# Two-layer hybrid retention and gated-linear-attention trunk with convolutional gated FFN

A Trainium2 kernel in Tile, and a series of changes to it. Each change is traced through the code, then its result is given.

The kernel runs two layers over 528 tokens, sixteen of them meta tokens, with activations stored transposed as eight tiles of 128 features. Weight blocks are loaded by `nc.sync` DMAs into `stage` tiles, split by ScalarE and VectorE into high and low fp16 halves in `unit` tiles of `wpool`, and multiplied, mostly by `product` as three matmuls per 128 rows, into fp32 PSUM. `mixer` computes four retention heads and four gated-linear-attention heads, `out_proj` and `ffn_down` end in two RMS norms each, and `last_down` produces the output rows by token tile. Python generators in `bg`, advanced by `tick`, interleave attention and norm work between the matmuls of the projections. Dependencies between instructions are tracked by Tile, and a pool slot passes to the next tile of its tag once every access to the earlier tile is done.

## The inputs

The reference program's inputs, by name, type and shape:

~~~text
x: float32 [1, 512, 1024]
meta_tokens: float32 [16, 1024]
pre_mix_norm: float32 [2, 1024]
w_in: float32 [2, 1024, 3600]
gla_gate_w2: float32 [2, 16, 256]
gla_gate_b: float32 [2, 256]
ret_norm_w: float32 [2, 512]
gla_norm_w: float32 [2, 512]
w_out: float32 [2, 1024, 1024]
post_mix_norm: float32 [2, 1024]
pre_ffn_norm: float32 [2, 1024]
ffn_up: float32 [2, 1024, 5632]
ffn_conv_w: float32 [2, 3, 5632]
ffn_conv_b: float32 [2, 5632]
ffn_down: float32 [2, 2816, 1024]
post_ffn_norm: float32 [2, 1024]
~~~

## The kernel

This version passes the check below.

~~~python
import math
from contextlib import ExitStack
import concourse.bass as bass
import concourse.tile as tile
from concourse import mybir
from concourse._compat import with_exitstack
F16 = mybir.dt.float16
F32 = mybir.dt.float32
U8 = mybir.dt.uint8
AF = mybir.ActivationFunctionType
ALU = mybir.AluOpType
P = 128
NMETA = 16
SEQ = 512
L = NMETA + SEQ
D = 1024
KD = D // P
DEPTH = 2
INW = 3600
DFF = 2816
KF = DFF // P
NH = 4
EPS = 1e-6
TAU = 16.0
ROPE_BASE = 10000.0
CHUNKS = [(0, 128), (128, 128), (256, 128), (384, 128), (512, 16)]
HALF = 256
SPLIT = 232
WN = max(272, L - SPLIT)
LEVELS = [1, 2, 4, 8, 16, 32, 64]
WX = [400, 272, 144, 16]
SX = 8.0
SW = 128.0
SA = 8.0
IXW = 1.0 / (SX * SW)
IW = 1.0 / SW
TICK = 2
PACED = 0
STAGES = 4
UNITS = 10
SLOTS = 41
AHEAD = 10
LEAD = 7
ULEAD = 5
MIX = (3, 7)
WARM = 20
IAW = 1.0 / (SA * SW)
C_RQ, C_RK, C_RV, C_RG, C_GQ, C_GK, C_GV, C_GR, C_GA = 0, 512, 1024, 1536, 2048, 2304, 2560, 3072, 3584
R_PRE, R_POST, R_PREF, R_POSTF, R_RET, R_GLA, R_GB = 0, 16, 32, 48, 64, 72, 80
NROW = 84
TILES = [("ga", 0)] + [(nm, h) for nm, n in (("gk", 2), ("gq", 2), ("gv", 4)) for h in range(n)]
TILES += [(nm, 2 * i + j) for i in range(2) for nm in ("rk", "rq", "rv") for j in range(2)]
TILES += [(nm, h) for nm in ("gr", "rg") for h in range(4)]
KPARTS = ((0, 8), (8, 8), (16, 6))
class Block:
    def __init__(self, kern, src, nk, c0, w):
        self.kern, self.src, self.nk, self.c0, self.w = kern, src, nk, c0, w
        self.unit = self.st = None
    def load(self):
        st = self.st = self.kern.stage.tile([P, self.nk, self.w], F32, tag="stage", name="st")
        self.kern.nc.sync.dma_start(st, self.src[:, self.c0 : self.c0 + self.w].rearrange("(k p) c -> p k c", p=P))
    def fetch(self):
        if self.unit is not None:
            return
        nc = self.kern.nc
        if self.st is None:
            self.load()
        st = self.st
        if self.w < 64:
            self.unit = self.kern.wpool.tile([P, self.nk, 2, self.w], F16, tag="unit", name="unit")
            u = self.unit.rearrange("p k i c -> p i k c")
        else:
            u = self.unit = self.kern.wpool.tile([P, 2, self.nk, self.w], F16, tag="unit", name="unit")
        nc.scalar.activation(u[:, 0], st, AF.Copy, scale=SW)
        nc.vector.scalar_tensor_tensor(out=u[:, 1], in0=st, scalar=SW, in1=u[:, 0], op0=ALU.mult, op1=ALU.subtract)
class Kern:
    def __init__(self, ctx, tc, a):
        self.tc, self.nc, self.a = tc, tc.nc, a
        nc = self.nc
        pool = lambda name, bufs, **kw: ctx.enter_context(tc.tile_pool(name=name, bufs=bufs, **kw))
        self.const = pool("const", 1)
        self.stage = pool("stage", STAGES)
        self.wpool = pool("wpool", UNITS)
        self.gen = pool("gen", SLOTS)
        self.small = pool("small", 4)
        self.pmm = pool("pmm", 3, space=bass.MemoryType.PSUM)
        self.pmx = pool("pmx", 5, space=bass.MemoryType.PSUM)
        self.bg = []
        self.rate = 1
    def spawn(self, gen):
        self.bg.append(gen)
    def tick(self, n=1):
        for _ in range(n):
            i = 0
            while i < len(self.bg):
                try:
                    if next(self.bg[i]) is None:
                        break
                    i += 1
                except StopIteration:
                    self.bg.pop(i)
    def finish(self, gen):
        if gen in self.bg:
            self.bg.remove(gen)
        for _ in gen:
            pass
    def drain(self):
        while self.bg:
            self.tick(TICK)
    def g(self, shape, dt=F32, name="g"):
        return self.gen.tile(shape, dt, tag="g", name=name)
    def sm(self, shape, name, dt=F32, bufs=None):
        return self.small.tile(shape, dt, tag=name, name=name, **({"bufs": bufs} if bufs else {}))
    def mm(self, shape, name="mm"):
        return self.pmm.tile(shape, F32, tag="mm", name=name)
    def mx(self, shape, name="mx"):
        return self.pmx.tile(shape, F32, tag="mx", name=name)
    def constants(self):
        nc, a, c = self.nc, self.a, self.const
        self.ident = c.tile([P, P], F32, name="ident")
        self.ones = c.tile([P, P], F32, name="ones")
        self.mhalf = c.tile([P, 8], F32, name="mhalf")
        self.par = c.tile([P, NROW], F32, name="par")
        self.pars = c.tile([P, 48], F32, name="pars")
        self.cvec = c.tile([P, 4 * 88], F32, name="cvec")
        nc.gpsimd.memset(self.ones, 1.0)
        nc.gpsimd.memset(self.mhalf, -0.5)
        nc.sync.dma_start(self.ident, a["c_ident"])
    def first_gains(self, r0):
        nc = self.nc
        pt = self.mx([P, 16], "ptc")
        nc.tensor.transpose(pt, r0[:16, :], self.ident[:16, :16])
        nc.vector.tensor_copy(self.par[:, 0:16], pt)
        nc.vector.tensor_scalar(out=self.pars[:, 0:16], in0=pt, scalar1=SX, scalar2=None, op0=ALU.mult)
    def gains(self):
        nc, a = self.nc, self.a
        rows = [self.g([P, P], F32, "rows") for i in range(5)]
        for nm, off in (("post_mix_norm", R_POST), ("pre_ffn_norm", R_PREF), ("post_ffn_norm", R_POSTF),
                        ("ret_norm_w", R_RET), ("gla_norm_w", R_GLA), ("gla_gate_b", R_GB)):
            n = 2 * a[nm].shape[1] // P
            nc.sync.dma_start(rows[0][off - 16 : off - 16 + n, :], a[nm].rearrange("l (t p) -> (l t) p", p=P))
        nc.sync.dma_start(rows[1][:88, :], a["ffn_conv_b"].rearrange("l (t p) -> (l t) p", p=P))
        cw = a["ffn_conv_w"].rearrange("l i (t p) -> (l i t) p", p=P)
        for i in range(3):
            nc.sync.dma_start(rows[2 + i][:88, :], cw[88 * i : 88 * (i + 1), :])
        yield
        pt = self.mx([P, 512], "ptc")
        n = NROW - 16
        nc.tensor.transpose(pt[:, :n], rows[0][:n, :], self.ident[:n, :n])
        for i in range(4):
            nc.tensor.transpose(pt[:, 96 + 88 * i : 96 + 88 * (i + 1)], rows[1 + i][:88, :], self.ident[:88, :88])
        nc.vector.tensor_copy(self.par[:, 16:], pt[:, :n])
        nc.vector.tensor_scalar(out=self.pars[:, 16:], in0=pt[:, :32], scalar1=SX, scalar2=None, op0=ALU.mult)
        nc.vector.tensor_copy(self.cvec, pt[:, 96 : 96 + 352])
        yield
    def mixer_constants(self):
        nc, a, c = self.nc, self.a, self.const
        self.mask = c.tile([P, len(LEVELS), 64], U8, name="mask")
        mf = self.g([P, len(LEVELS), 64], F32, "maskf")
        nc.sync.dma_start(mf, a["c_mask"].rearrange("p (l c) -> p l c", l=len(LEVELS)))
        nc.gpsimd.tensor_copy(out=self.mask, in_=mf)
        yield
    def tables(self):
        nc, a = self.nc, self.a
        self.cosT = self.g([P, L], F32, "cosT")
        self.sinT = self.g([P, L], F32, "sinT")
        self.dtab = [self.g([P, L], F32, "dtab") for _ in range(NH)]
        nc.sync.dma_start(self.cosT, a["c_cos"])
        nc.sync.dma_start(self.sinT, a["c_sin"])
        yield
        for h in range(NH):
            nc.sync.dma_start(self.dtab[h], a["c_decay"][:, h * L : (h + 1) * L])
        yield
    def rstd(self, ss, n, scale, eps, w=P):
        nc = self.nc
        t = self.sm([P, 8], "rs_t")
        r = self.sm([P, 8], "rs_r")
        nc.vector.tensor_scalar(out=t[:w, :n], in0=ss, scalar1=scale, scalar2=eps, op0=ALU.mult, op1=ALU.add)
        nc.gpsimd.tensor_tensor(out=r[:w, :n], in0=t[:w, :n], in1=self.mhalf[:w, :n], op=ALU.pow)
        return r
    def split(self, dst, src, n0, n1):
        self.nc.scalar.activation(dst[:, 0, n0:n1], src, AF.Copy)
        self.nc.vector.tensor_tensor(out=dst[:, 1, n0:n1], in0=src, in1=dst[:, 0, n0:n1], op=ALU.subtract)
    def token_rstd(self, acc, n0, n1, out):
        nc = self.nc
        n = n1 - n0
        nk = next(i for i in range(1, 9) if n % i == 0 and n // i <= P)
        w = n // nk
        st = self.mx([P, 8], "nst")
        for i in range(nk):
            nc.tensor.matmul(st[:w, i : i + 1], acc[:, i * w : (i + 1) * w], self.ones[:, :1], start=True, stop=True)
        r = self.rstd(st[:w, :nk], nk, 1.0 / D, EPS, w)
        yield
        bc = self.mx([P, WN], "nbc")
        for i in range(nk):
            dg = self.sm([P, P], "ndg")
            nc.vector.tensor_scalar(out=dg[:w, :w], in0=self.ident[:w, :w], scalar1=r[:w, i : i + 1], scalar2=None, op0=ALU.mult)
            nc.tensor.matmul(bc[:, i * w : (i + 1) * w], self.ones[:w, :], dg[:w, :w], start=True, stop=True)
        out.append(bc)
    def sumsq(self, acc, k, src, n, last):
        nc = self.nc
        if k == 0:
            nc.scalar.activation(acc[:, :n], src, AF.Square)
        else:
            sq = self.sm([P, WN], "sq", bufs=3)
            nc.scalar.activation(sq[:, :n], src, AF.Square)
            eng = nc.vector if last else nc.gpsimd
            eng.tensor_tensor(out=acc[:, :n], in0=acc[:, :n], in1=sq[:, :n], op=ALU.add)
    def norms(self, m, acc, xh, n0, n1, rpost, rpre):
        nc = self.nc
        n = n1 - n0
        yield
        out = []
        yield from self.token_rstd(acc, n0, n1, out)
        bc = out[0]
        acc2 = self.sm([P, WN], "acc", bufs=4)
        for k in range(KD):
            t = self.sm([P, WN], "tmp")
            nc.vector.scalar_tensor_tensor(out=t[:, :n], in0=m[k][:, n0:n1], scalar=self.par[:, rpost + k : rpost + k + 1],
                                           in1=bc[:, :n], op0=ALU.mult, op1=ALU.mult)
            nc.gpsimd.tensor_tensor(out=self.h[:, k, n0:n1], in0=self.h[:, k, n0:n1], in1=t[:, :n], op=ALU.add)
            self.sumsq(acc2, k, self.h[:, k, n0:n1], n, True)
            if k in (3, 6):
                yield
        yield
        yield from self.token_rstd(acc2, n0, n1, out)
        bc = out[1]
        for k in range(KD):
            t = self.sm([P, WN], "tmp")
            nc.vector.scalar_tensor_tensor(out=t[:, :n], in0=self.h[:, k, n0:n1], scalar=self.pars[:, rpre + k : rpre + k + 1],
                                           in1=bc[:, :n], op0=ALU.mult, op1=ALU.mult)
            self.split(xh[k], t[:, :n], n0, n1)
    def product(self, ps, units, rhs, n0, n1):
        nc = self.nc
        n = n1 - n0
        tot = len(units)
        for i, ((w, kk), x) in enumerate(zip(units, rhs)):
            nc.tensor.matmul(ps[:, :n], w[:, 0, kk, :], x[:, 0, n0:n1], start=i == 0, stop=False)
            nc.tensor.matmul(ps[:, :n], w[:, 0, kk, :], x[:, 1, n0:n1], start=False, stop=False)
            nc.tensor.matmul(ps[:, :n], w[:, 1, kk, :], x[:, 0, n0:n1], start=False, stop=i == tot - 1)
            if i % 8 == 7 and i + 1 < tot:
                self.tick(self.rate)
    def load_x(self):
        nc, a = self.nc, self.a
        self.xh = [self.g([P, 2, L], F16, "xh") for _ in range(KD)]
        self.h = self.const.tile([P, KD, L], F32, name="h")
        self.ss = self.const.tile([P, 10], F32, name="ss")
        nc.vector.memset(self.ss, 1.0)
        self.xs = []
        for t, (c0, w) in enumerate(CHUNKS):
            xt = [self.g([P, 512], F32, "xt") for _ in range(2)]
            for i in range(2):
                sl = slice(512 * i, 512 * (i + 1))
                if t == 0:
                    nc.sync.dma_start(xt[i][:NMETA, :], a["meta_tokens"][:, sl])
                    nc.sync.dma_start(xt[i][NMETA:, :], a["x"][0, : P - NMETA, sl])
                else:
                    nc.sync.dma_start(xt[i][:w, :], a["x"][0, c0 - NMETA : c0 - NMETA + w, sl])
            self.xs.append(xt)
            if t == 1:
                rows = self.g([P, P], F32, "rows")
                nc.sync.dma_start(rows[:16, :], a["pre_mix_norm"].rearrange("l (t p) -> (l t) p", p=P))
                for j in range(2):
                    self.blocks[j].load()
        for j in range(2, 4):
            self.blocks[j].load()
        return rows
    def start(self):
        nc = self.nc
        rows = self.load_x()
        first = self.const.tile([P, 8], F32, name="first")
        nc.scalar.activation(first, self.mhalf, AF.Square)
        wu = self.mx([P, P], "warm")
        for _ in range(WARM):
            nc.tensor.matmul(wu, self.ones, self.ones, start=True, stop=True)
        ys = [[self.g([P, 512], F32, "yt") for _ in range(2)] for _ in range(2)]
        for t in range(2):
            self.squares(t, ys[t])
        r = [self.row_rstd(t) for t in range(2)]
        self.first_gains(rows)
        self.blocks[0].fetch()
        for t in range(2):
            nc.scalar.activation(ys[t][0], self.xs[t][0], AF.Copy, scale=r[t][:, 0:1])
            nc.vector.tensor_scalar(out=ys[t][1], in0=self.xs[t][1], scalar1=r[t][:, 0:1], scalar2=None, op0=ALU.mult)
        self.blocks[1].fetch()
        for k in range(KD):
            self.first_part(k, ys, 0, 2, 0, HALF)
            if k in MIX:
                self.blocks[2 + MIX.index(k)].fetch()
    def squares(self, t, y):
        nc = self.nc
        w = CHUNKS[t][1]
        for i in range(2):
            x, acc = self.xs[t][i][:w], self.ss[:w, 2 * t + i : 2 * t + i + 1]
            if i:
                nc.vector.scalar_tensor_tensor(out=y[i][:w], in0=x, scalar=1.0, in1=x, op0=ALU.mult, op1=ALU.mult, accum_out=acc)
            else:
                nc.scalar.activation(y[i][:w], x, AF.Square, accum_out=acc)
    def row_rstd(self, t):
        s = self.sm([P, 1], "sst")
        self.nc.vector.tensor_tensor(out=s, in0=self.ss[:, 2 * t : 2 * t + 1], in1=self.ss[:, 2 * t + 1 : 2 * t + 2], op=ALU.add)
        return self.rstd(s, 1, 1.0 / D, EPS)
    def first_part(self, k, ys, t0, t1, n0, n1):
        nc = self.nc
        n = n1 - n0
        pt = self.mx([P, WN], "ptx")
        for t in range(t0, t1):
            c0, w = CHUNKS[t]
            nc.tensor.transpose(pt[:, c0 - n0 : c0 - n0 + w], ys[t - t0][k // 4][:w, k % 4 * P : (k % 4 + 1) * P], self.ident[:w, :w])
        gain = self.pars[:, R_PRE + k : R_PRE + k + 1]
        nc.scalar.activation(self.xh[k][:, 0, n0:n1], pt[:, :n], AF.Copy, scale=gain)
        nc.vector.scalar_tensor_tensor(out=self.xh[k][:, 1, n0:n1], in0=pt[:, :n], scalar=gain,
                                       in1=self.xh[k][:, 0, n0:n1], op0=ALU.mult, op1=ALU.subtract)
    def first_xh(self, t0, t1, n0, n1):
        nc = self.nc
        ys = []
        for t in range(t0, t1):
            w = CHUNKS[t][1]
            y = [self.g([P, 512], F32, "yt") for _ in range(2)]
            ys.append(y)
            self.squares(t, y)
            r = self.row_rstd(t)
            for i in range(2):
                nc.vector.tensor_scalar(out=y[i][:w], in0=self.xs[t][i][:w], scalar1=r[:w, 0:1], scalar2=None, op0=ALU.mult)
            yield
        for k in range(KD):
            self.first_part(k, ys, t0, t1, n0, n1)
            if k % 2:
                yield
    def raw_h(self):
        nc = self.nc
        for t0, t1, n0, n1 in [(0, 2, 0, HALF), (2, 5, HALF, L)]:
            for k in range(KD):
                if k % 4 == 0:
                    yield
                pt = self.mx([P, WN], "pth")
                for t in range(t0, t1):
                    c0, w = CHUNKS[t]
                    nc.tensor.transpose(pt[:, c0 - n0 : c0 - n0 + w], self.xs[t][k // 4][:w, k % 4 * P : (k % 4 + 1) * P], self.ident[:w, :w])
                nc.scalar.activation(self.h[:, k, n0:n1], pt[:, : n1 - n0], AF.Copy)
    def plan(self):
        a = self.a
        self.blocks, self.key = [], {}
        def add(key, *args):
            self.key[key] = len(self.blocks)
            self.blocks.append(Block(self, *args))
        cols = {"rk": C_RK, "rq": C_RQ, "rv": C_RV, "rg": C_RG, "gk": C_GK, "gq": C_GQ, "gv": C_GV, "gr": C_GR}
        for l in range(DEPTH):
            for nm, h in TILES:
                add((l, nm, h), a["w_in"][l], KD, *((C_GA, 16) if nm == "ga" else (cols[nm] + P * h, P)))
            for i in range(KD):
                add((l, "out", i), a["w_out"][l], KD, P * i, P)
            for i in range(KF):
                add((l, "upa", i), a["ffn_up"][l], KD, P * i, P)
                add((l, "upg", i), a["ffn_up"][l], KD, DFF + P * i, P)
            if l < DEPTH - 1:
                for i in range(KD):
                    for kk, nk in KPARTS:
                        add((l, "dn", i, kk), a["ffn_down"][l][kk * P : (kk + nk) * P], nk, P * i, P)
            else:
                for i in range(2):
                    for kk in range(0, KF, 2):
                        add((l, "dn", i, kk), a["ffn_down"][l][kk * P : (kk + 2) * P], 2, 512 * i, 512)
    def block(self, *key, ahead=AHEAD):
        i = self.key[key]
        for j in range(i, min(len(self.blocks), i + ahead)):
            self.blocks[j].fetch()
        return self.blocks[i].unit
    def project(self, u, evac, half, base=0):
        n0, n1 = ((base, SPLIT), (SPLIT, L))[half]
        ps = self.mm([P, WN], "pj")
        self.product(ps, [(u, k) for k in range(KD)], self.xh, n0, n1)
        evac(ps[:, : n1 - n0], n0, n1)
    def project_rank(self, u, out, half):
        nc = self.nc
        n0, n1 = ((0, SPLIT), (SPLIT, L))[half]
        ps = self.mm([P, WN], "pj")
        n = n1 - n0
        for k in range(KD):
            nc.tensor.matmul(ps[:32, :n], u[:, k, :, :], self.xh[k][:, 0, n0:n1], start=k == 0, stop=False)
            nc.tensor.matmul(ps[:16, :n], u[:, k, 0, :], self.xh[k][:, 1, n0:n1], start=False, stop=k == KD - 1)
        nc.scalar.activation(out[:, n0:n1], ps[:32, :n], AF.Copy, scale=IXW)
    def vt_evac(self, vt):
        return lambda ps, n0, n1: self.nc.scalar.activation(vt[:, n0:n1], ps, AF.Copy, scale=IXW)
    def v_natural(self, vt):
        nc = self.nc
        vn = self.g([P, 4, P], F32, "vn")
        vnt = self.sm([16, P], "vnt", bufs=6)
        pt = self.mx([P, 4, P], "ptv")
        pt2 = self.mx([P, P], "ptv2")
        for j in range(4):
            nc.tensor.transpose(pt[:, j, :], vt[:, j * P : (j + 1) * P], self.ident)
        nc.tensor.transpose(pt2[:16, :], vt[:, 512:528], self.ident)
        nc.scalar.activation(vn, pt, AF.Copy)
        nc.scalar.activation(vnt, pt2[:16, :], AF.Copy)
        return lambda j: vn[:, j, :] if j < 4 else vnt
    def head_out(self, blocks, vn, wcol, gate, slot, ret):
        nc = self.nc
        o = self.mx([P, 4, P], "o")
        o2 = self.mx([P, P], "o2")
        for i in range(5):
            wi = CHUNKS[i][1]
            dst = o[:, i, :] if i < 4 else o2[:wi, :]
            for j in range(i + 1):
                wj = CHUNKS[j][1]
                nc.tensor.matmul(dst, blocks(j, i)[:wj], vn(j), start=j == 0, stop=j == i)
        yield
        mv = self.sm([P, 5, 2], "mv")
        nc.gpsimd.memset(mv[:, 4, :], 1.0)
        for i in range(5):
            wi = CHUNKS[i][1]
            src = o[:, i, :] if i < 4 else o2[:wi, :]
            st = self.sm([P, 6], "bst", bufs=8)
            nc.vector.bn_stats(out=st[:wi], in_=src)
            nc.vector.bn_aggr(out=mv[:wi, i, :], in_=st[:wi])
        if ret:
            r = self.rstd(mv[:, :, 1], 5, 1.0, EPS)
        else:
            q = self.sm([P, 5], "ms")
            nc.vector.tensor_tensor(out=q, in0=mv[:, :, 0], in1=mv[:, :, 0], op=ALU.mult)
            nc.vector.tensor_tensor(out=q, in0=q, in1=mv[:, :, 1], op=ALU.add)
            r = self.rstd(q, 5, 1.0, EPS * 64.0)
        yield
        on = self.g([P, 4, P], F32, "on")
        ont = self.sm([16, P], "ont", bufs=8)
        onv = lambda i: on[:, i, :] if i < 4 else ont
        for i in range(5):
            wi = CHUNKS[i][1]
            src = o[:, i, :] if i < 4 else o2[:wi, :]
            if ret:
                nc.vector.tensor_scalar(out=onv(i), in0=src, scalar1=mv[:wi, i, 0:1], scalar2=r[:wi, i : i + 1],
                                        op0=ALU.subtract, op1=ALU.mult)
            else:
                nc.vector.tensor_scalar(out=onv(i), in0=src, scalar1=r[:wi, i : i + 1], scalar2=None, op0=ALU.mult)
        while gate[0] is None:
            yield "waits"
        merged = self.merged[slot] = self.g([P, 2, L], F16, "merged")
        for t0, t1, n0, n1 in [(0, 2, 0, HALF), (2, 5, HALF, L)]:
            yield
            pt = self.mx([P, WN], "pto")
            for t in range(t0, t1):
                c0, w = CHUNKS[t]
                nc.tensor.transpose(pt[:, c0 - n0 : c0 - n0 + w], onv(t), self.ident[:w, :w])
            t = self.sm([P, WN], "tmp")
            n = n1 - n0
            nc.vector.scalar_tensor_tensor(out=t[:, :n], in0=pt[:, :n], scalar=self.par[:, wcol : wcol + 1], in1=gate[0][:, n0:n1],
                                           op0=ALU.mult, op1=ALU.mult)
            self.split(merged, t[:, :n], n0, n1)
    def rope(self, ps, dst, n0, n1):
        nc = self.nc
        n = n1 - n0
        b = self.sm([P, WN], "tmp")
        nc.vector.tensor_tensor(out=dst[:, n0:n1], in0=ps, in1=self.cosT[:, n0:n1], op=ALU.mult)
        nc.scalar.activation(b[0:64, :n], ps[64:128], AF.Copy)
        nc.scalar.activation(b[64:128, :n], ps[0:64], AF.Copy)
        nc.vector.tensor_tensor(out=b[:, :n], in0=b[:, :n], in1=self.sinT[:, n0:n1], op=ALU.mult)
        nc.gpsimd.tensor_tensor(out=dst[:, n0:n1], in0=dst[:, n0:n1], in1=b[:, :n], op=ALU.add)
    def ret_scores(self, hd, kT, qT, res):
        nc = self.nc
        pa, pb, pc = self.g([P, L], F32, "pa"), self.g([P, 400], F32, "pb"), self.g([P, 432], F32, "pc")
        tiles = [pa, pb, pc[:, 0:272], pc[:, 272:416], pc[:, 416:432]]
        for j in range(5):
            c0, w = CHUNKS[j]
            for n0 in range(c0, L, 272):
                n1 = min(L, n0 + 272)
                ps = self.mx([P, WN], "rs")
                nc.tensor.matmul(ps[:w, : n1 - n0], kT[:, c0 : c0 + w], qT[:, n0:n1], start=True, stop=True)
                nc.vector.tensor_tensor(out=tiles[j][:w, n0 - c0 : n1 - c0], in0=ps[:w, : n1 - n0], in1=self.dtab[hd][:w, n0 - c0 : n1 - c0], op=ALU.mult)
            yield
        res["sc"] = lambda j, i: tiles[j][:, CHUNKS[i][0] - CHUNKS[j][0] : CHUNKS[i][0] - CHUNKS[j][0] + CHUNKS[i][1]]
    def gla_decay(self, l, gaT, pr, res):
        nc = self.nc
        col = R_GB + 2 * l + pr
        bias = self.par[:, col : col + 1]
        nb = self.g([P, L], F32, "nl")
        e = self.g([P, L], F32, "ne")
        for n0, n1 in ((0, SPLIT), (SPLIT, L)):
            z = self.mx([P, WN], "z")
            zz = z[:, : n1 - n0]
            nc.tensor.matmul(zz, self.w2[:, pr * P : (pr + 1) * P], gaT[:, n0:n1], start=True, stop=True)
            nc.scalar.activation(e[:, n0:n1], zz, AF.Abs, bias=bias)
            nc.vector.tensor_scalar(out=nb[:, n0:n1], in0=zz, scalar1=bias, scalar2=0.0, op0=ALU.add, op1=ALU.min)
        yield
        nc.scalar.activation(e, e, AF.Exp, scale=-1.0)
        nc.scalar.activation(e, e, AF.Ln, bias=1.0)
        nc.vector.tensor_tensor(out=nb, in0=nb, in1=e, op=ALU.subtract)
        yield
        a = res["a"] = self.g([P, L], F32, "a")
        nc.scalar.activation(a, nb, AF.Exp, scale=0.25 / TAU)
        nc.scalar.activation(a, a, AF.Square)
        nc.scalar.activation(a, a, AF.Square)
        yield
    def level_scores(self, li, x, dg, dt):
        nc = self.nc
        lv = LEVELS[li]
        v = lambda t: t.rearrange("p (b two l) -> p b two l", two=2, l=lv)
        pbs = [self.mx([P, 512], "lps") for _ in range(2)]
        for c in range(5 if lv <= 8 else 4):
            c0, w = CHUNKS[c]
            for i, j in ((0, 0), (0, 1), (1, 0)):
                for h in range(2):
                    hs = slice(64 * h, 64 * h + 64)
                    q = v(x[hs, j, c0 : c0 + w])[:, :, 1, :]
                    dst = pbs[h][:, 64 * c : 64 * c + 64] if c < 4 else pbs[h][:16, 256:264]
                    nc.tensor.matmul(dst, x[hs, i, c0 : c0 + w], q, start=(i, j) == (0, 0), stop=i == 1)
        for h in range(2):
            pb = pbs[h]
            ps, pst = pb[:, :256].rearrange("p (c t) -> p c t", c=4), pb[:16, 256:264]
            if lv == 64:
                nc.vector.copy_predicated(dg[h][:, :, 64:128], self.mask[:, li, None, :].to_broadcast([P, 4, 64]), ps)
            else:
                o4 = dg[h].rearrange("p c (b two l) -> p c b two l", two=2, l=lv)[:, :, :, 1, :]
                m4 = self.mask[:, li, None, :].rearrange("p o (b l) -> p o b l", l=lv).to_broadcast([P, 4, 64 // lv, lv])
                nc.vector.copy_predicated(o4, m4, ps.rearrange("p c (b l) -> p c b l", l=lv))
            if lv <= 8:
                o4 = dt[:, h].rearrange("p (b two l) -> p b two l", two=2, l=lv)[:, :, 1, :]
                m4 = self.mask[:16, li, :8].rearrange("p (b l) -> p b l", l=lv)
                nc.vector.copy_predicated(o4, m4, pst.rearrange("p (b l) -> p b l", l=lv))
    def gla_scores(self, kq, a, res):
        nc = self.nc
        kT, qT = kq[:, 0, :], kq[:, 1, :]
        dg = [self.g([P, 4, P], F32, "dg") for _ in range(2)]
        dt = self.sm([16, 2, 16], "dgt", bufs=2)
        idb = self.ident[:, None, :].to_broadcast([P, 4, P])
        for h in range(2):
            hs = slice(64 * h, 64 * h + 64)
            ps = self.mx([P, 4, P], "d0")
            for c in range(4):
                nc.tensor.matmul(ps[:, c, :], kT[hs, c * P : (c + 1) * P], qT[hs, c * P : (c + 1) * P], start=True, stop=True)
            nc.vector.tensor_tensor(out=dg[h], in0=ps, in1=idb, op=ALU.mult)
            ptl = self.mx([P, 16], "ptl")
            nc.tensor.matmul(ptl[:16, :], kT[hs, 512:528], qT[hs, 512:528], start=True, stop=True)
            nc.vector.tensor_tensor(out=dt[:, h], in0=ptl[:16], in1=self.ident[:16, :16], op=ALU.mult)
        yield
        nc.vector.tensor_tensor(out=qT, in0=qT, in1=a, op=ALU.mult)
        tots = self.g([P, L], F32, "tots")
        tot, toff = a, 0
        xs = {}
        for step in range(len(LEVELS) + 1):
            if step < len(LEVELS):
                lv = LEVELS[step]
                n = L if lv <= 8 else 512
                nb = n // (2 * lv)
                v = lambda t: t.rearrange("p (b two l) -> p b two l", two=2, l=lv)
                x = xs[step] = self.g([P, 2, n], F16, "lvx")
                k0 = v(kT[:, :n])
                p0, b0, t0, l0 = [list(d) for d in k0.ap]
                both = bass.AP(tensor=k0.tensor, offset=k0.offset, ap=[p0, b0, [L + lv, 2], l0])
                nc.scalar.activation(v(x[:, 0]), both, AF.Copy)
                nc.vector.tensor_tensor(out=v(x[:, 1]), in0=both, in1=v(x[:, 0]), op=ALU.subtract)
                t2 = tot[:, : n // lv].rearrange("p (b two) -> p b two", two=2)
                nc.gpsimd.tensor_tensor(out=k0[:, :, 0, :], in0=k0[:, :, 0, :], in1=t2[:, :, 1:2].to_broadcast([P, nb, lv]), op=ALU.mult)
                q1 = v(qT[:, :n])[:, :, 1, :]
                nc.vector.tensor_tensor(out=q1, in0=q1, in1=t2[:, :, 0:1].to_broadcast([P, nb, lv]), op=ALU.mult)
                tn = tots[:, toff : toff + nb]
                toff += nb
                nc.vector.tensor_tensor(out=tn, in0=t2[:, :, 0], in1=t2[:, :, 1], op=ALU.mult)
                tot = tn
            if step > 0:
                self.level_scores(step - 1, xs.pop(step - 1), dg, dt)
            yield
        kx = self.g([P, 2, 512], F16, "kx")
        self.split(kx, kT[:, :512], 0, 512)
        yield
        qa, qb = self.g([P, 400], F32, "qa"), self.g([P, 432], F32, "qb")
        qx = [qa, qb[:, 0:272], qb[:, 272:416], qb[:, 416:432]]
        for j in range(4):
            nq = min(P, WX[j])
            nc.gpsimd.tensor_copy(out=qx[j][:, :nq], in_=qT[:, P * (j + 1) : P * (j + 1) + nq])
        for j in (2, 1, 0):
            nc.vector.tensor_scalar(out=qx[j][:, P:], in0=qx[j + 1], scalar1=tot[:, j + 1 : j + 2], scalar2=None, op0=ALU.mult)
        qha, qhb = self.g([P, 2, 400], F16, "qha"), self.g([P, 2, 432], F16, "qhb")
        self.split(qha, qa, 0, 400)
        self.split(qhb, qb, 0, 432)
        qh = [qha, qhb[:, :, 0:272], qhb[:, :, 272:416], qhb[:, :, 416:432]]
        yield
        xs = [[], []]
        tl = [None, None]
        for j in range(4):
            pss = [self.mx([P, 400], "xps") for _ in range(2)]
            wj = WX[j]
            for a0, b0 in ((0, 0), (0, 1), (1, 0)):
                for h in range(2):
                    hs = slice(64 * h, 64 * h + 64)
                    nc.tensor.matmul(pss[h][:, :wj], kx[hs, a0, j * P : (j + 1) * P], qh[j][hs, b0, :], start=(a0, b0) == (0, 0), stop=a0 == 1)
            for h in range(2):
                if j < 2:
                    tl[h] = self.g([P, 400 if j == 0 else 432], F32, "xsc")
                t = tl[h][:, :wj] if j < 2 else tl[h][:, 272:416] if j == 2 else tl[h][:, 416:432]
                nc.scalar.activation(t, pss[h][:, :wj], AF.Copy)
                xs[h].append(t)
            yield
        def blocks(h):
            def f(j, i):
                if i == j:
                    return dg[h][:, j, :] if j < 4 else dt[:, h, :]
                b = P * (i - j - 1)
                return xs[h][j][:, b : b + CHUNKS[i][1]]
            return f
        res["sc"] = [blocks(0), blocks(1)]
    def mixer(self, l):
        nc = self.nc
        self.merged = [None] * KD
        gaT = self.g([32, L], F32, "gaT")
        self.w2 = self.g([32, 256], F32, "w2")
        for i in range(2):
            nc.sync.dma_start(self.w2[16 * i : 16 * (i + 1), :], self.a["gla_gate_w2"][l])
        out, vnat, gates = {}, {}, {("gr", h): [None] for h in range(4)} | {("rg", h): [None] for h in range(4)}
        def evac(nm, h):
            def f(ps, n0, n1):
                if (nm, h) not in out:
                    out[nm, h] = self.g([P, L], F32, nm)
                    if base and nm in ("rq", "gr", "rg"):
                        nc.gpsimd.memset(out[nm, h][:, :base], 0.0)
                t = out[nm, h]
                if nm in ("rk", "rq"):
                    self.rope(ps, t, n0, n1)
                else:
                    nc.scalar.activation(t[:, n0:n1], ps, AF.Silu if nm in gates_n else AF.Copy, scale=IXW)
            return f
        base = 0 if l < DEPTH - 1 else 14
        gates_n = ("gr", "rg")
        kq = [self.gen.tile([P, 2, L], F32, tag="kq", name="kq", bufs=2) for _ in range(2)]
        for pr in range(2):
            out["gk", pr], out["gq", pr] = kq[pr][:, 0, :], kq[pr][:, 1, :]
            if base:
                nc.gpsimd.memset(kq[pr][:, 1, :base], 0.0)
        def gla(pr):
            res = {}
            yield from self.gla_decay(l, gaT, pr, res)
            yield from self.gla_scores(kq[pr], res["a"], res)
            for h in range(2):
                hd = 2 * pr + h
                while ("gv", hd) not in vnat:
                    yield "waits"
                yield from self.head_out(res["sc"][h], vnat["gv", hd], R_GLA + 4 * l + hd, gates["gr", hd], 4 + hd, False)
        def ret(hd):
            res = {}
            yield from self.ret_scores(hd, out["rk", hd], out["rq", hd], res)
            while ("rv", hd) not in vnat:
                yield "waits"
            yield from self.head_out(res["sc"], vnat["rv", hd], R_RET + 4 * l + hd, gates["rg", hd], hd, True)
        def vtr(key):
            yield
            vnat[key] = self.v_natural(out[key])
            yield
        def done(nm, h):
            if (nm, h) == ("gq", 1):
                self.spawn(gla(0))
                self.spawn(gla(1))
            elif nm in ("gv", "rv"):
                self.bg.insert(0, vtr((nm, h)))
            elif nm == "rq":
                self.spawn(ret(h))
            elif nm in gates_n:
                gates[nm, h][0] = out[nm, h]
        self.spawn(self.tables())
        self.rate = TICK
        seq = [(t, 0) for t in TILES[:LEAD]] + [(t, 1) for t in TILES[:LEAD]] + [(t, hf) for t in TILES[LEAD:] for hf in range(2)]
        for i, ((nm, h), half) in enumerate(seq):
            if i == LEAD:
                self.finish(self.later)
            if nm == "ga":
                self.project_rank(self.block(l, nm, h), gaT, half)
            else:
                self.project(self.block(l, nm, h), evac(nm, h), half, base if nm in ("rq", "gq", "gr", "rg") else 0)
            if half:
                done(nm, h)
            self.tick(TICK)
        self.rate = 1
        self.drain()
    def halves(self, l):
        return ((0 if l < DEPTH - 1 else 14, SPLIT), (SPLIT, L))
    def out_proj(self, l):
        nc = self.nc
        m = [self.g([P, L], F32, "m") for _ in range(KD)]
        xh = [self.g([P, 2, L], F16, "xh") for _ in range(KD)]
        order = [4, 5, 6, 7, 0, 1, 2, 3]
        gens = []
        for n0, n1 in self.halves(l):
            acc = self.sm([P, WN], "acc", bufs=4)
            for ct in range(KD):
                u = self.block(l, "out", ct)
                ps = self.mm([P, WN], "po")
                self.product(ps, [(u, k) for k in order], [self.merged[k] for k in order], n0, n1)
                nc.scalar.activation(m[ct][:, n0:n1], ps[:, : n1 - n0], AF.Copy, scale=IW)
                self.sumsq(acc, ct, m[ct][:, n0:n1], n1 - n0, ct == KD - 1)
                self.tick()
            gens.append(self.norms(m, acc, xh, n0, n1, R_POST + 8 * l, R_PREF + 8 * l))
            (self.spawn if PACED else self.finish)(gens[-1])
        self.finish(gens[0])
        self.xh, self.later = xh, gens[1]
    def ffn_up(self, l):
        nc = self.nc
        base = 0 if l < DEPTH - 1 else 14
        lo = 0 if l < DEPTH - 1 else NMETA
        av = []
        us = {}
        def conv(u, c, col):
            ci = lambda i: 88 + (l * 3 + i) * 44 + col
            nc.scalar.activation(c[:, lo:L], u[:, 2 + lo : 2 + L], AF.Identity, scale=self.cvec[:, ci(2) : ci(2) + 1],
                                 bias=self.cvec[:, l * 44 + col : l * 44 + col + 1])
            for i in (1, 0):
                nc.vector.scalar_tensor_tensor(out=c[:, lo:L], in0=u[:, i + lo : i + L], scalar=self.cvec[:, ci(i) : ci(i) + 1],
                                               in1=c[:, lo:L], op0=ALU.mult, op1=ALU.add)
        def one(key, i, half):
            n0, n1 = self.halves(l)[half]
            unit = self.block(l, key, i)
            if half == 0:
                u = self.g([P, 2 + L], F32, "u")
                if l < DEPTH - 1:
                    nc.gpsimd.memset(u[:, 0:2], 0.0)
                us[key, i] = u
            u = us[key, i]
            ps = self.mm([P, WN], "pu")
            self.product(ps, [(unit, k) for k in range(KD)], self.xh, n0, n1)
            nc.scalar.activation(u[:, 2 + n0 : 2 + n1], ps[:, : n1 - n0], AF.Copy, scale=IXW)
            self.tick()
        pend = []
        def finish(col):
            ca = self.g([P, L], F32, "ca")
            cg = self.g([P, L], F32, "cg")
            conv(us.pop(("upa", col)), ca, col)
            nc.scalar.activation(ca[:, lo:], ca[:, lo:], AF.Gelu_apprx_tanh)
            conv(us.pop(("upg", col)), cg, KF + col)
            flush()
            pend.append((ca, cg))
        def flush():
            while pend:
                ca, cg = pend.pop()
                nc.vector.scalar_tensor_tensor(out=cg[:, lo:], in0=ca[:, lo:], scalar=SA, in1=cg[:, lo:], op0=ALU.mult, op1=ALU.mult)
                t = self.g([P, 2, L], F16, "ffa")
                self.split(t, cg[:, lo:], lo, L)
                av.append(t)
        for half in range(2):
            for i in range(ULEAD):
                one("upa", i, half)
                one("upg", i, half)
                if half:
                    finish(i)
            if half == 0:
                self.finish(self.later)
        for i in range(ULEAD, KF):
            for half in range(2):
                one("upa", i, half)
                one("upg", i, half)
            finish(i)
        flush()
        return av
    def ffn_down(self, l, av):
        nc = self.nc
        m = [self.g([P, L], F32, "m") for _ in range(KD)]
        xh = [self.g([P, 2, L], F16, "xh") for _ in range(KD)]
        accs = [self.sm([P, WN], "acc", bufs=4) for _ in range(2)]
        hv = ((0, SPLIT), (SPLIT, L))
        gens = []
        for g in range(2):
            for half, (n0, n1) in enumerate(hv):
                for ct in range(4 * g, 4 * g + 4):
                    ps = self.mm([P, WN], "pd")
                    units = []
                    for kk, nk in KPARTS:
                        u = self.block(l, "dn", ct, kk, ahead=12 if half == 0 else AHEAD)
                        units += [(u, k) for k in range(nk)]
                    self.product(ps, units, av, n0, n1)
                    nc.scalar.activation(m[ct][:, n0:n1], ps[:, : n1 - n0], AF.Copy, scale=IAW)
                    self.sumsq(accs[half], ct, m[ct][:, n0:n1], n1 - n0, ct == KD - 1)
                    self.tick()
                if g == 1:
                    gens.append(self.norms(m, accs[half], xh, n0, n1, R_POSTF + 8 * l, R_PRE + 8 * (l + 1)))
                    (self.spawn if PACED else self.finish)(gens[-1])
        self.finish(gens[0])
        self.xh, self.later = xh, gens[1]
    def last_down(self, l, av):
        nc = self.nc
        gbc = [self.g([P, 512], F32, "gbc") for _ in range(2)]
        for i in range(2):
            nc.gpsimd.dma_start(gbc[i], self.a["post_ffn_norm"][l : l + 1, 512 * i : 512 * (i + 1)].to_broadcast([P, 512]))
        ys = [[self.g([P, 512], F32, "yo") for _ in range(2)] for _ in range(4)]
        ss = self.sm([P, 8], "sso", bufs=1)
        def part(i, toks):
            if i:
                for t in toks:
                    self.spawn(residual(t))
            pss = [self.mm([P, 512], "pl") if i or j < 3 else self.mx([P, 512], "pl") for j, _ in enumerate(toks)]
            for k in range(KF):
                u = self.block(l, "dn", i, k // 2 * 2)
                for ps, t in zip(pss, toks):
                    c0 = NMETA + P * t
                    xa, xb = av[k][:, 0, c0 : c0 + P], av[k][:, 1, c0 : c0 + P]
                    nc.tensor.matmul(ps, xa, u[:, 0, k % 2, :], start=k == 0, stop=False)
                    nc.tensor.matmul(ps, xa, u[:, 1, k % 2, :], start=False, stop=False)
                    nc.tensor.matmul(ps, xb, u[:, 0, k % 2, :], start=False, stop=k == KF - 1)
                if k % 4 == 3:
                    self.tick()
            for ps, t in zip(pss, toks):
                sq = self.g([P, 512], F32, "sqo")
                nc.scalar.activation(sq, ps, AF.Square, scale=IAW, accum_out=ss[:, 2 * t + i : 2 * t + i + 1])
                nc.vector.scalar_tensor_tensor(out=ys[t][i], in0=ps, scalar=IAW, in1=gbc[i], op0=ALU.mult, op1=ALU.mult)
        def final(t):
            s = self.sm([P, 1], "sst")
            nc.vector.tensor_tensor(out=s, in0=ss[:, 2 * t : 2 * t + 1], in1=ss[:, 2 * t + 1 : 2 * t + 2], op=ALU.add)
            r = self.rstd(s, 1, 1.0 / D, EPS)
            for i in range(2):
                nc.vector.scalar_tensor_tensor(out=ys[t][i], in0=ys[t][i], scalar=r[:, 0:1], in1=hps[t][i], op0=ALU.mult, op1=ALU.add)
                nc.sync.dma_start(self.a["out"][0, P * t : P * (t + 1), 512 * i : 512 * (i + 1)], ys[t][i])
        hps = {}
        def residual(t):
            c0 = NMETA + P * t
            hps[t] = []
            for i in range(2):
                hp = self.mx([P, 4, P], "hp")
                for k in range(4):
                    nc.tensor.transpose(hp[:, k, :], self.h[:, 4 * i + k, c0 : c0 + P], self.ident)
                hps[t].append(hp.rearrange("p a b -> p (a b)"))
                yield
        part(0, (0, 1, 2, 3))
        part(1, (0, 1))
        final(0)
        final(1)
        part(1, (2,))
        final(2)
        part(1, (3,))
        final(3)
    def run(self):
        self.plan()
        self.constants()
        with self.tc.manual_schedule(engines={mybir.EngineType.Activation, mybir.EngineType.DVE, mybir.EngineType.SP}):
            self.start()
        self.later = self.first_xh(2, 5, HALF, L)
        for gen in (self.later, self.gains(), self.mixer_constants(), self.raw_h()):
            self.spawn(gen)
        for l in range(DEPTH):
            self.mixer(l)
            self.out_proj(l)
            av = self.ffn_up(l)
            if l < DEPTH - 1:
                self.ffn_down(l, av)
            else:
                self.finish(self.later)
                self.last_down(l, av)
@with_exitstack
def hybrid_trunk(ctx: ExitStack, tc: tile.TileContext, a):
    Kern(ctx, tc, a).run()
_INS = ["x", "meta_tokens", "pre_mix_norm", "w_in", "gla_gate_w2", "gla_gate_b", "ret_norm_w", "gla_norm_w", "w_out",
        "post_mix_norm", "pre_ffn_norm", "ffn_up", "ffn_conv_w", "ffn_conv_b", "ffn_down", "post_ffn_norm"]
def _constants():
    import numpy as np
    c = {"c_ident": np.eye(P, dtype=np.float32)}
    half = 64
    inv = (ROPE_BASE ** (-(np.arange(half, dtype=np.float32) / np.float32(half)).astype(np.float64))).astype(np.float32)
    ang = (inv[:, None] * np.arange(L, dtype=np.float32)[None, :]).astype(np.float64)
    cos, sin = np.cos(ang) * IXW, np.sin(ang) * IXW
    c["c_cos"] = np.concatenate([cos, cos]).astype(np.float32)
    c["c_sin"] = np.concatenate([-sin, sin]).astype(np.float32)
    diff = np.arange(L)[None, :] - np.arange(P)[:, None]
    dec = np.zeros((P, NH, L))
    for h in range(NH):
        dec[:, h, :] = np.where(diff >= 0, np.exp(np.log(1.0 - 2.0 ** (-5.0 - h)) * np.maximum(diff, 0)), 0.0) * 128 ** -0.5
    c["c_decay"] = dec.reshape(P, NH * L).astype(np.float32)
    s = np.arange(P)[:, None]
    masks = []
    for lv in LEVELS:
        b = np.arange(64)[None, :] // lv
        masks.append((s // (2 * lv) == b) & (s % (2 * lv) < lv))
    c["c_mask"] = np.concatenate(masks, axis=1).astype(np.float32)
    return c
def kernel(**inputs):
    import numpy as np
    import concourse.bacc as bacc
    from concourse.bass_utils import run_bass_kernel_spmd
    nc = bacc.Bacc("TRN2", target_bir_lowering=False, num_devices=1)
    arrays, a = {}, {}
    src = {n: np.ascontiguousarray(inputs[n]) for n in _INS}
    src.update(_constants())
    for n, v in src.items():
        arrays[f"in_{n}"] = v
        a[n] = nc.dram_tensor(f"in_{n}", v.shape, mybir.dt.from_np(v.dtype), kind="ExternalInput").ap()
    a["out"] = nc.dram_tensor("out_0", (1, SEQ, D), F32, kind="ExternalOutput").ap()
    with tile.TileContext(nc, auto_bufs=True, schedule_with_timeline_sim=True) as tc:
        hybrid_trunk(tc, a)
    r = run_bass_kernel_spmd(nc, [arrays], core_ids=[0])
    return r.results[0]["out_0"]
~~~

## The check

Each version is built for the chip and then run in the instruction-level simulator with its race detector on. The run must end, and the outputs must be finite and agree with the reference within bounds. A version can fail by a data race (a PSUM bank conflict among them), a semaphore race, a deadlock, NaN or inf, wrong values, a read of memory that it has not written, or a refusal by the build. The simulator fills memory that was never written with NaN and refuses most reads of bytes that still belong to an earlier tile. Tile gives a tile its slot at its first write; tiles of one tag take their slots in the order in which the code first writes them, while other ready work may be reordered; a deadlock over slots is found when the kernel is built.

## Change 1, to the kernel above

~~~diff
--- before.py
+++ after.py
@@ -41,9 +41,10 @@
 SLOTS = 41
 AHEAD = 10
 LEAD = 7
+LEAD2 = 7
 ULEAD = 5
 MIX = (3, 7)
-WARM = 20
+WARM = 24
 IAW = 1.0 / (SA * SW)
 C_RQ, C_RK, C_RV, C_RG, C_GQ, C_GK, C_GV, C_GR, C_GA = 0, 512, 1024, 1536, 2048, 2304, 2560, 3072, 3584
 R_PRE, R_POST, R_PREF, R_POSTF, R_RET, R_GLA, R_GB = 0, 16, 32, 48, 64, 72, 80
@@ -181,14 +182,20 @@
     def split(self, dst, src, n0, n1):
         self.nc.scalar.activation(dst[:, 0, n0:n1], src, AF.Copy)
         self.nc.vector.tensor_tensor(out=dst[:, 1, n0:n1], in0=src, in1=dst[:, 0, n0:n1], op=ALU.subtract)
-    def token_rstd(self, acc, n0, n1, out):
+    def cut(self, n):
+        nk = next(i for i in range(1, 9) if n % i == 0 and n // i <= P)
+        return nk, n // nk
+    def token_sum(self, st, sq, n, first=True, last=True):
+        nk, w = self.cut(n)
+        for i in range(nk):
+            self.nc.tensor.matmul(st[:w, i : i + 1], sq[:, i * w : (i + 1) * w], self.ones[:, :1], start=first, stop=last)
+    def token_rstd(self, acc, n0, n1, out, st=None):
         nc = self.nc
         n = n1 - n0
-        nk = next(i for i in range(1, 9) if n % i == 0 and n // i <= P)
-        w = n // nk
-        st = self.mx([P, 8], "nst")
-        for i in range(nk):
-            nc.tensor.matmul(st[:w, i : i + 1], acc[:, i * w : (i + 1) * w], self.ones[:, :1], start=True, stop=True)
+        nk, w = self.cut(n)
+        if st is None:
+            st = self.mx([P, 8], "nst")
+            self.token_sum(st, acc, n)
         r = self.rstd(st[:w, :nk], nk, 1.0 / D, EPS, w)
         yield
         bc = self.mx([P, WN], "nbc")
@@ -206,24 +213,30 @@
             nc.scalar.activation(sq[:, :n], src, AF.Square)
             eng = nc.vector if last else nc.gpsimd
             eng.tensor_tensor(out=acc[:, :n], in0=acc[:, :n], in1=sq[:, :n], op=ALU.add)
-    def norms(self, m, acc, xh, n0, n1, rpost, rpre):
+    def norms(self, m, acc, xh, n0, n1, rpost, rpre, onpe=False):
         nc = self.nc
         n = n1 - n0
         yield
         out = []
         yield from self.token_rstd(acc, n0, n1, out)
         bc = out[0]
-        acc2 = self.sm([P, WN], "acc", bufs=4)
+        acc2 = None if onpe else self.sm([P, WN], "acc", bufs=4)
+        st = self.mx([P, 8], "nst") if onpe else None
         for k in range(KD):
             t = self.sm([P, WN], "tmp")
             nc.vector.scalar_tensor_tensor(out=t[:, :n], in0=m[k][:, n0:n1], scalar=self.par[:, rpost + k : rpost + k + 1],
                                            in1=bc[:, :n], op0=ALU.mult, op1=ALU.mult)
             nc.gpsimd.tensor_tensor(out=self.h[:, k, n0:n1], in0=self.h[:, k, n0:n1], in1=t[:, :n], op=ALU.add)
-            self.sumsq(acc2, k, self.h[:, k, n0:n1], n, True)
+            if onpe:
+                sq = self.sm([P, WN], "sq", bufs=3)
+                nc.scalar.activation(sq[:, :n], self.h[:, k, n0:n1], AF.Square)
+                self.token_sum(st, sq, n, k == 0, k == KD - 1)
+            else:
+                self.sumsq(acc2, k, self.h[:, k, n0:n1], n, True)
             if k in (3, 6):
                 yield
         yield
-        yield from self.token_rstd(acc2, n0, n1, out)
+        yield from self.token_rstd(acc2, n0, n1, out, st)
         bc = out[1]
         for k in range(KD):
             t = self.sm([P, WN], "tmp")
@@ -656,9 +669,10 @@
                 gates[nm, h][0] = out[nm, h]
         self.spawn(self.tables())
         self.rate = TICK
-        seq = [(t, 0) for t in TILES[:LEAD]] + [(t, 1) for t in TILES[:LEAD]] + [(t, hf) for t in TILES[LEAD:] for hf in range(2)]
+        lead = LEAD if l == 0 else LEAD2
+        seq = [(t, 0) for t in TILES[:lead]] + [(t, 1) for t in TILES[:lead]] + [(t, hf) for t in TILES[lead:] for hf in range(2)]
         for i, ((nm, h), half) in enumerate(seq):
-            if i == LEAD:
+            if i == lead:
                 self.finish(self.later)
             if nm == "ga":
                 self.project_rank(self.block(l, nm, h), gaT, half)
@@ -767,7 +781,7 @@
                     self.sumsq(accs[half], ct, m[ct][:, n0:n1], n1 - n0, ct == KD - 1)
                     self.tick()
                 if g == 1:
-                    gens.append(self.norms(m, accs[half], xh, n0, n1, R_POSTF + 8 * l, R_PRE + 8 * (l + 1)))
+                    gens.append(self.norms(m, accs[half], xh, n0, n1, R_POSTF + 8 * l, R_PRE + 8 * (l + 1), half == 1))
                     (self.spawn if PACED else self.finish)(gens[-1])
         self.finish(gens[0])
         self.xh, self.later = xh, gens[1]
@@ -877,7 +891,7 @@
         arrays[f"in_{n}"] = v
         a[n] = nc.dram_tensor(f"in_{n}", v.shape, mybir.dt.from_np(v.dtype), kind="ExternalInput").ap()
     a["out"] = nc.dram_tensor("out_0", (1, SEQ, D), F32, kind="ExternalOutput").ap()
-    with tile.TileContext(nc, auto_bufs=True, schedule_with_timeline_sim=True) as tc:
+    with tile.TileContext(nc, schedule_with_timeline_sim=True) as tc:
         hybrid_trunk(tc, a)
     r = run_bass_kernel_spmd(nc, [arrays], core_ids=[0])
     return r.results[0]["out_0"]
~~~

The change sums the squares of the second half's second norm in `ffn_down` on TensorE through `token_sum`, adds `LEAD2`, raises `WARM` to 24 and drops `auto_bufs=True`. Two things are to be checked: whether the columns of `st`, sharing one PSUM bank, each keep all eight `k` contributions, and whether the pools' written `bufs` suffice with `st` held in `pmx` across yields.

For half 1, n = 528 - 232 = 296, so `cut` gives four columns of 74. At `k == 0` all four matmuls carry `start=True`. The Trainium skill (PSUM — Partial Sum Buffer) states that such a matmul clears the written bits of its whole bank over the quadrants it writes. Columns 0 to 2 lose their bits, so `k == 1` overwrites them; only column 3 keeps eight terms. That fault would show only in a run; slots are settled earlier, in the build.

With `PACED = 0`, `finish` runs `norms` straight through: two `nst` and two `nbc` fit five `pmx` slots. `wpool` now has its written ten. `fetch` returns early once `unit` exists, so all three `part(1, ...)` calls share eleven `dn` units. Ten fill the pool; the eleventh, for k = 20 and 21, waits.

Those ten await their last readers in `part(1, (3,))`, whose `pl` needs a fourth `mm` slot. The three held `pl` tiles, tokens 0 to 2, finish only after k = 21, which reads the eleventh unit. The circle closes.

Verdict: it deadlocks.

Result: the version deadlocked.

~~~text
DeadlockException: Deadlock detected!
Tile unit_15941 (needed by I-15942, InstActivation from kernel.py::75) is waiting for a slot of tag 'unit' (without tag= or offset=, a tile's tag is its name) of pool 'wpool' (bufs=10); all of that tag's slots are held by unit_15649, unit_15678, unit_15707, unit_15736, unit_15765, unit_15794, unit_15823, unit_15852, unit_15881, unit_15924.
Tile hp_16140 (needed by I-16141, InstMatmult from kernel.py::828) is waiting for a slot of tag 'mx' of pool 'pmx' (bufs=5); all of that tag's slots are held by hp_15956, hp_15985, hp_16014, hp_16043, hp_16123.
Tile pl_16200 (needed by I-16201, InstMatmult from kernel.py::805) is waiting for a slot of tag 'mm' of pool 'pmm' (bufs=3); all of that tag's slots are held by pl_15920, pl_15921, pl_16110.
[cut]
~~~

## Change 2, to the kernel above

~~~diff
--- before.py
+++ after.py
@@ -43,7 +43,7 @@
 LEAD = 7
 ULEAD = 5
 MIX = (3, 7)
-WARM = 20
+WARM = 24
 IAW = 1.0 / (SA * SW)
 C_RQ, C_RK, C_RV, C_RG, C_GQ, C_GK, C_GV, C_GR, C_GA = 0, 512, 1024, 1536, 2048, 2304, 2560, 3072, 3584
 R_PRE, R_POST, R_PREF, R_POSTF, R_RET, R_GLA, R_GB = 0, 16, 32, 48, 64, 72, 80
~~~

The change raises `WARM` from 20 to 24, so `start` issues four more matmuls into `wu`. Two things are to be checked: whether `self.ones` is written before every matmul on `wu` reads it, and whether the `pmx` slot of `wu`, which no instruction reads, is released for the later `mx` tiles.

`constants` issues `nc.gpsimd.memset(self.ones, 1.0)` before `run` enters `start`, and `ones` has its own slot in the `const` pool with no later write. Each of the 24 passes of `for _ in range(WARM)` reads it as both operands. That read after write between GpSimd and TensorE is tracked per tile, so a semaphore holds the first matmul until the memset is complete. Every matmul on `wu` reads ones.

`wu` is [128, 128] fp32, 512 bytes per partition, inside one 2 KiB bank; `pmm` and `pmx` are written with 3 + 5 = 8 banks whatever `WARM` is. Each matmul has `start=True, stop=True`, so none depends on what the bank held, and the Trainium skill (TensorE: Matmul & The Clock Gate) states that matmuls complete in program order.

The release of `wu` depends on its accessors, which are these 24 matmuls; no reader is needed. `wu` is the first `mx` tile written, and its matmuls wait only for `ones`. Its slot therefore returns after the 24th, and `ptc` and `ptx` can be served.

Verdict: it passes the check.

Result: the version passed the check.

## Change 3, to the kernel above

~~~diff
--- before.py
+++ after.py
@@ -825,8 +825,8 @@
     def run(self):
         self.plan()
         self.constants()
-        with self.tc.manual_schedule(engines={mybir.EngineType.Activation, mybir.EngineType.DVE, mybir.EngineType.SP}):
-            self.start()
+        self.load_x()
+        self.finish(self.first_xh(0, 2, 0, HALF))
         self.later = self.first_xh(2, 5, HALF, L)
         for gen in (self.later, self.gains(), self.mixer_constants(), self.raw_h()):
             self.spawn(gen)
~~~

The change replaces the manually scheduled `start` with a call of `load_x` followed by `first_xh` run to its end on the first two chunks. Two things are to be checked: whether `self.pars[:, 0:16]` is written before `first_part` and `norms` read it, and whether the `stage` tiles that `load_x` fills are consumed by `fetch` before their slots are needed.

`first_part` takes `gain = self.pars[:, R_PRE + k : R_PRE + k + 1]` with `R_PRE` = 0 and hands it to the ScalarE activation as `scale`, then to VectorE as `scalar`. Columns 0 to 15 of `pars` have one writer, `first_gains`, and its only call stands in `start`, which `run` no longer enters. `gains` is spawned after this `first_xh` has run to its end, and it writes only `self.pars[:, 16:]`. The `rows` tile that `load_x` returns is dropped. So the activation for k = 0 reads column 0 of a tile region that nothing writes. `norms` in `ffn_down` of layer 0 would later read columns 8 to 15 in the same state; columns 0 to 15 of `par` are also unwritten.

`load_x` loads blocks 0 to 3 into the four `stage` slots, and `first_xh` takes none. The first `block` call in `mixer` runs `fetch` on blocks 0 to 3, whose two readers free each slot, before block 4 is loaded. The stage order holds.

The run stops at the unwritten gain in `pars`.

Verdict: it reads memory that it has not written, or goes out of bounds.

Result: the version read memory that it had not written, or went out of bounds.

~~~text
RuntimeError: Attempt to read data for sbuf tensor pars_80 (id: 10) accessed memory that's uninitialized
~~~

## Change 4, on top of change 2

~~~diff
--- before.py
+++ after.py
@@ -794,9 +794,9 @@
                 if k % 4 == 3:
                     self.tick()
             for ps, t in zip(pss, toks):
+                nc.vector.scalar_tensor_tensor(out=ys[t][i], in0=ps, scalar=IAW, in1=gbc[i], op0=ALU.mult, op1=ALU.mult)
                 sq = self.g([P, 512], F32, "sqo")
                 nc.scalar.activation(sq, ps, AF.Square, scale=IAW, accum_out=ss[:, 2 * t + i : 2 * t + i + 1])
-                nc.vector.scalar_tensor_tensor(out=ys[t][i], in0=ps, scalar=IAW, in1=gbc[i], op0=ALU.mult, op1=ALU.mult)
         def final(t):
             s = self.sm([P, 1], "sst")
             nc.vector.tensor_tensor(out=s, in0=ss[:, 2 * t : 2 * t + 1], in1=ss[:, 2 * t + 1 : 2 * t + 2], op=ALU.add)
@@ -877,7 +877,7 @@
         arrays[f"in_{n}"] = v
         a[n] = nc.dram_tensor(f"in_{n}", v.shape, mybir.dt.from_np(v.dtype), kind="ExternalInput").ap()
     a["out"] = nc.dram_tensor("out_0", (1, SEQ, D), F32, kind="ExternalOutput").ap()
-    with tile.TileContext(nc, auto_bufs=True, schedule_with_timeline_sim=True) as tc:
+    with tile.TileContext(nc, schedule_with_timeline_sim=True) as tc:
         hybrid_trunk(tc, a)
     r = run_bass_kernel_spmd(nc, [arrays], core_ids=[0])
     return r.results[0]["out_0"]
~~~

The change makes `part` write `ys[t][i]` before `sq` and drops `auto_bufs=True` from the `TileContext`. Two things are to be checked: whether the `g` slots can serve `ys` and `sqo` in the new order of first writes, and whether the `bufs` written for every pool suffice for the tiles live together throughout the kernel.

Each `ys[t][i]` now gets its first write before its `sq`. In `last_down` the long-lived `g` tiles are 22 `av`, two `gbc` and eight `ys`, 32 of 41 slots. Nine remain for `sqo`, which no line reads, so each is released after its own Square. The new order is served.

Without the option the written counts bind: ten `unit`, five `mx`, three `mm` slots. `fetch` returns early when `self.unit is not None`, so `part(1, (0, 1))`, `part(1, (2,))` and `part(1, (3,))` read the same eleven `dn` units of i = 1. By k = 2 of the first, ten fill `wpool` and the eleventh, for k = 20 and 21, finds no slot.

Each of the ten stays held until its matmuls in `part(1, (3,))`. Those write a fourth `pl`, while the `mm` slots hold the `pl` of tokens 0, 1 and 2. None of these reaches its `ys` product and Square before k = 21, which reads the eleventh unit. The wait is a closed circle; five `hp` tiles, awaiting `final`, stall behind it.

Verdict: it deadlocks.

Result: the version deadlocked.

~~~text
DeadlockException: Deadlock detected!
Tile unit_15920 (needed by I-15921, InstActivation from kernel.py::74) is waiting for a slot of tag 'unit' (without tag= or offset=, a tile's tag is its name) of pool 'wpool' (bufs=10); all of that tag's slots are held by unit_15628, unit_15657, unit_15686, unit_15715, unit_15744, unit_15773, unit_15802, unit_15831, unit_15860, unit_15903.
Tile hp_16119 (needed by I-16120, InstMatmult from kernel.py::814) is waiting for a slot of tag 'mx' of pool 'pmx' (bufs=5); all of that tag's slots are held by hp_15935, hp_15964, hp_15993, hp_16022, hp_16102.
Tile pl_16179 (needed by I-16180, InstMatmult from kernel.py::791) is waiting for a slot of tag 'mm' of pool 'pmm' (bufs=3); all of that tag's slots are held by pl_15899, pl_15900, pl_16089.
[cut]
~~~

## Change 5, to the kernel above

~~~diff
--- before.py
+++ after.py
@@ -877,7 +877,7 @@
         arrays[f"in_{n}"] = v
         a[n] = nc.dram_tensor(f"in_{n}", v.shape, mybir.dt.from_np(v.dtype), kind="ExternalInput").ap()
     a["out"] = nc.dram_tensor("out_0", (1, SEQ, D), F32, kind="ExternalOutput").ap()
-    with tile.TileContext(nc, auto_bufs=True, schedule_with_timeline_sim=True) as tc:
+    with tile.TileContext(nc, schedule_with_timeline_sim=True) as tc:
         hybrid_trunk(tc, a)
     r = run_bass_kernel_spmd(nc, [arrays], core_ids=[0])
     return r.results[0]["out_0"]
~~~

The change removes `auto_bufs=True` from the `TileContext`, so the pools are built without that option. Two things are to be checked: whether the `SLOTS` buffers of `gen` cover the `g` tiles live together in every phase, and whether the `bufs` written for `small`, `pmm` and `pmx` let the interleaved generators proceed without a cyclic wait for slots.

In `last_down` the long-lived `g` tiles are 22 `av`, two `gbc` and eight `ys`: 32 of the 41 `SLOTS`. Nine are left for `sqo`, released after each Square. `gen` covers this phase.

`small` serves `sso`, one tile in a slot of its own, and the short-lived `sst`, `rs_t` and `rs_r`. `pmm` has three slots, `pmx` five, and `wpool`, beside them, `UNITS` = 10. `fetch` returns at once when `self.unit is not None`, so `part(1, (0, 1))`, `part(1, (2,))` and `part(1, (3,))` share eleven `dn` units of i = 1. At k = 2 of the first call ten occupy `wpool`, and the eleventh, for k = 20 and 21, waits.

A slot of those ten frees after its last reader, a matmul of `part(1, (3,))`. That matmul writes a fourth `pl`, and the three `mm` slots hold the `pl` of tokens 0, 1 and 2. They free only after the Square and product behind k = 21, which reads the eleventh unit. Five `hp` tiles, two for each of tokens 0 and 1 and one for 2, fill `pmx` behind the same sums. Nothing can move.

Verdict: it deadlocks.

Result: the version deadlocked.

~~~text
DeadlockException: Deadlock detected!
Tile unit_15916 (needed by I-15917, InstActivation from kernel.py::74) is waiting for a slot of tag 'unit' (without tag= or offset=, a tile's tag is its name) of pool 'wpool' (bufs=10); all of that tag's slots are held by unit_15624, unit_15653, unit_15682, unit_15711, unit_15740, unit_15769, unit_15798, unit_15827, unit_15856, unit_15899.
Tile hp_16115 (needed by I-16116, InstMatmult from kernel.py::814) is waiting for a slot of tag 'mx' of pool 'pmx' (bufs=5); all of that tag's slots are held by hp_15931, hp_15960, hp_15989, hp_16018, hp_16098.
Tile pl_16175 (needed by I-16176, InstMatmult from kernel.py::791) is waiting for a slot of tag 'mm' of pool 'pmm' (bufs=3); all of that tag's slots are held by pl_15895, pl_15896, pl_16085.
[cut]
~~~
